# A change to a kernel

A Trainium2 kernel in raw Bass. Each change is traced through the code before it is run; then its result is given, and at the end why.

## The inputs

From the reference program:

~~~python
D_MODEL = 1024
BATCH = 1
SEQ = 1024
DEPTH = 2
GRID_W = 64
CTX_LEN = 256
HEAD_DIM = 64
GROUP_HEADS = 4
GROUP_WIDTH = GROUP_HEADS * HEAD_DIM
N_MIXERS = 4
MIX_WIDTH = N_MIXERS * GROUP_WIDTH
KV_HEADS = 2
KV_GROUPS = GROUP_HEADS // KV_HEADS
KV_WIDTH = KV_HEADS * HEAD_DIM
GDN_CONV = 3
GDN_CHUNK = 64
HGRN_CHUNK = 16
Q_BLOCK = 128
WINDOW = 128
ROPE_THETA = 10000.0
D_FF = 2816
FFN_CONV = 3
N_MOD = 6
EPS = 1e-6
NEG = -1e30
F32 = jnp.float32
IN_SIZES = (
    3 * GROUP_WIDTH,
    GROUP_WIDTH,
    2 * GROUP_HEADS,
    2 * GROUP_HEADS,
    GROUP_WIDTH,
    2 * KV_WIDTH,
    GROUP_WIDTH,
    2 * KV_WIDTH,
    GROUP_WIDTH,
    2 * GROUP_WIDTH,
    GROUP_WIDTH,
    GROUP_WIDTH,
)
IN_WIDTH = sum(IN_SIZES)
kernel_name = 'hybrid_parallel_heads_dit_block'
_drawn_inputs = setup_inputs
def setup_inputs(seed: int = 0) -> dict:
    key = jax.random.key(seed)
    ks = jax.random.split(key, 25)
    def normal(k, shape, scale):
        return jax.random.normal(k, shape, F32) * scale
    def gain(k, shape):
        return 1.0 + 0.05 * jax.random.normal(k, shape, F32)
    dt = jnp.exp(jax.random.uniform(ks[14], (DEPTH, 2, GROUP_HEADS), F32, math.log(1e-3), math.log(1e-1)))
    return {
        'x': normal(ks[0], (BATCH, SEQ, D_MODEL), 1.0),
        'c': normal(ks[1], (BATCH, D_MODEL), 1.0),
        'ctx': normal(ks[2], (BATCH, CTX_LEN, D_MODEL), 1.0),
        'c_ctx': normal(ks[3], (D_MODEL,), 1.0),
        'ada_w': normal(ks[4], (DEPTH, D_MODEL, N_MOD * D_MODEL), D_MODEL ** -0.5),
        'ada_b': normal(ks[5], (DEPTH, N_MOD * D_MODEL), 0.02),
        'norm_pre_mix': gain(ks[6], (DEPTH, D_MODEL)),
        'norm_post_mix': gain(ks[7], (DEPTH, D_MODEL)),
        'norm_pre_ffn': gain(ks[8], (DEPTH, D_MODEL)),
        'norm_post_ffn': gain(ks[9], (DEPTH, D_MODEL)),
        'w_in': normal(ks[10], (DEPTH, D_MODEL, IN_WIDTH), D_MODEL ** -0.5),
        'w_out': normal(ks[11], (DEPTH, MIX_WIDTH, D_MODEL), MIX_WIDTH ** -0.5),
        'gdn_conv_w': normal(ks[12], (DEPTH, GDN_CONV, 3 * GROUP_WIDTH), GDN_CONV ** -0.5),
        'gdn_a_log': jnp.log(jax.random.uniform(ks[13], (DEPTH, 2, GROUP_HEADS), F32, 1.0, 16.0)),
        'gdn_dt_bias': dt + jnp.log(-jnp.expm1(-dt)),
        'gdn_norm': gain(ks[15], (DEPTH, HEAD_DIM)),
        'attn_q_norm': gain(ks[16], (DEPTH, HEAD_DIM)),
        'attn_k_norm': gain(ks[17], (DEPTH, HEAD_DIM)),
        'swa_sink': normal(ks[18], (DEPTH, GROUP_HEADS), 0.5),
        'hgrn_lb_raw': normal(ks[19], (DEPTH, 2, GROUP_WIDTH), 0.5),
        'hgrn_norm': gain(ks[20], (DEPTH, HEAD_DIM)),
        'ffn_w_up': normal(ks[21], (DEPTH, D_MODEL, 2 * D_FF), D_MODEL ** -0.5),
        'ffn_conv_w': normal(ks[22], (DEPTH, FFN_CONV, 2 * D_FF), FFN_CONV ** -0.5),
        'ffn_conv_b': normal(ks[23], (DEPTH, 2 * D_FF), 0.02),
        'ffn_w_down': normal(ks[24], (DEPTH, D_FF, D_MODEL), D_FF ** -0.5),
    }
def setup_inputs(seed=0):
    import zlib
    import numpy as np
    out = dict(_drawn_inputs(seed))
    spreads = {}
    factors = {'gdn_norm': 2.953,
     'attn_q_norm': 8.0,
     'attn_k_norm': 8.0,
     'swa_sink': 59.076,
     'hgrn_lb_raw': 7.213,
     'hgrn_norm': 2.904,
     'ffn_conv_b': 4.096}
    for name, (base, spread) in spreads.items():
        noise = np.random.default_rng([zlib.crc32(name.encode()), seed]).standard_normal(out[name].shape)
        drawn = base * np.exp(spread * noise) if base else spread * noise
        out[name] = jnp.asarray(drawn.astype(out[name].dtype))
    for name, factor in factors.items():
        out[name] = (out[name] * factor).astype(out[name].dtype)
    return out
~~~

## The kernel

This version passes the check below. Parts that the changes do not touch are left out, as marked.

~~~python
from contextlib import ExitStack
import numpy as np
import concourse.bass as bass
from concourse import mybir
ALU = mybir.AluOpType
ACT = mybir.ActivationFunctionType
F32 = mybir.dt.float32
F32R = mybir.dt.float32r
U32 = mybir.dt.uint32
BF16 = mybir.dt.bfloat16
AX_X = mybir.AxisListType.X
P = 128
D_MODEL = 1024
SEQ = 1024
CTX = 256
T = SEQ + CTX
DEPTH = 2
# ... lines 18 to 22 left out
KF = D_FF // P
# ... lines 24 to 29 left out
T_HF, T_HI, T_BK, T_BV, T_CK, T_CV, T_GK, T_GV, T_GQ, T_Z, T_BQ, T_CQ, T_HQ, T_HG, T_BETA = (
# ... lines 31 to 33 left out
N_IN = 27
# ... lines 35 to 41 left out
V_FBIAS = V_FCONV + 3 * 2 * KF
V_GNORM = V_FBIAS + 2 * KF
V_QNORM = V_GNORM + 1
V_KNORM = V_QNORM + 1
V_HNORM = V_KNORM + 1
# ... lines 47 to 66 left out
C_BAND = C_PAIR + 2 * PAIRS * HD
C_COS = C_BAND + 3 * P
C_SIN = C_COS + SEQ
NC = C_SIN + SEQ
N_BASE = C_EYE
N_MIX = C_BAND
# ... lines 73 to 103 left out
class Chip:
    def __init__(self, nc):
        self.nc = nc
        self.count = 0
# ... lines 108 to 115 left out
    def twin(self, stack, name, shape):
        whole = self.sb(stack, name, shape)
        offset = self.nc.sbuf_base - 4 * int(np.prod(shape[1:]))
# ... lines 119 to 121 left out
    def sem(self, stack, name):
        return stack.enter_context(self.nc.semaphore(f"{name}_{self.count}"))
    def sems(self, stack, name, n):
        return [self.sem(stack, f"{name}{i}") for i in range(n)]
    def mark(self, name):
        if name not in self.lent:
            if len(self.lent) == len(self.marks):
                self.marks.append(Mark(self.sem(self.whole, f"mark{len(self.marks)}")))
            self.lent[name] = self.marks[len(self.lent)]
        return self.lent[name]
# ... lines 132 to 135 left out
    def vec(self, col, n=1):
        return self.vecs[:, col:col + n]
# ... lines 138 to 141 left out
class Mark:
    def __init__(self, sem):
        self.sem, self.base = sem, 0
    def at(self, n):
        return self.base + n
def load_phase(k, a):
    with k.phase() as st:
        own_a, vecs_dve, diff_act, own_v = (k.sem(st, s) for s in ("own_a", "vecs_dve", "diff_act", "own_v"))
        vecs_in, x_in = k.sem(st, "vecs_in"), k.sem(st, "x_in")
        with k.nc.Block() as block:
            @block.sync
            def _(sp):
                sp.dma_start(k.all_vecs[:, :, :], a["vecs"]).then_inc(vecs_in, 16)
                sp.dma_start(k.consts[:, :], a["consts"][:, 0:N_BASE]).then_inc(x_in, 16)
# ... lines 156 to 227 left out
    def __init__(self, k, st, n, m_shift, m_scale, sq, acc, r, ps, spill=None, ada=None):
# ... lines 229 to 394 left out
def input_projection_phase(k, a, layer):
    with k.phase() as st:
        w_hi = k.sb(st, "w_hi", [P, 2, KD, P], F32R)
        raw, w_lo = k.twin(st, "w_raw", [P, 2, KD, P])
        assert layer == 0 or k.nc.sbuf_base == k.factor_at
        out = k.sb(st, "rows", [P, 2, T])
# ... lines 401 to 426 left out
        def load(sp, s, tile):
            sp.wait_ge(w_free[s], 1)
            sp.sem_inc(w_free[s], -1)
            sp.dma_start(raw[:, s], a["w_in"][layer, tile]).then_inc(w_in[s], 16)
# ... lines 431 to 434 left out
        def round_weights(act, s):
            act.wait_ge(w_in[s], 16)
            act.sem_inc(w_in[s], -16)
            act.activation(w_hi[:, s], raw[:, s], ACT.Copy).then_inc(own_a, 1)
# ... lines 439 to 441 left out
        def rest_of_weights(dve, s):
            dve.wait_ge(hi_dve[s], 1)
            dve.sem_inc(hi_dve[s], -1)
            dve.tensor_tensor(w_lo[:, s], raw[:, s], w_hi[:, s].bitcast(F32), ALU.subtract).then_inc(own_v, 1)
# ... lines 446 to 453 left out
        def taps(dve, s, tile, n):
# ... lines 455 to 457 left out
            for lo, hi in conv_parts(n):
                dve.scalar_tensor_tensor(out[:, s, lo + 1:hi], x[:, lo:hi - 1], k.vec(V_GCONV + j), out[:, s, lo + 1:hi],
                                         ALU.mult, ALU.add).then_inc(tap_done.sem, 1)
            for e, (lo, hi) in enumerate(conv_parts(n)):
                dve.wait_ge(tap_done.sem, tap_done.at(first + e + 1))
                dve.scalar_tensor_tensor(out[:, s, lo:hi - 1], x[:, lo + 1:hi], k.vec(V_GCONV + 12 + j), out[:, s, lo:hi - 1],
# ... lines 464 to 472 left out
        def collect(act, s, tile, n, more=True, next_item=None, func=ACT.Copy):
# ... lines 474 to 476 left out
            if next_item is not None:
# ... lines 478 to 484 left out
            act.dma_start(k.rows[tile][:, 0:n], out[:, s, 0:n]).then_inc(out_free[s], 16)
            if more:
                round_weights(act, s)
        def collect_conv(act, s, tile, n, next_item):
# ... lines 489 to 495 left out
            act.activation(out[:, s, 0:n], ps[s][:, 0:n], ACT.Copy, scale=k.vec(V_GCONV + 6 + j)).then_inc(centre_done.sem, 1)
# ... lines 497 to 502 left out
            act.dma_start(k.rows[tile][:, 0:n], out[:, s, 0:n]).then_inc(out_free[s], 16)
        with k.nc.Block() as block:
            @block.sync
            def _(sp):
# ... lines 507 to 516 left out
                sp.dma_start(k.mix[:, 0:N_MIX - N_BASE], a["consts"][:, N_BASE:N_MIX]).then_inc(mix_in, 16)
# ... lines 518 to 564 left out
            def _(act):
# ... lines 566 to 583 left out
                for tile in range(T_GQ + 2, N_IN - 3):
                    func = ACT.Silu if tile in (T_Z, T_Z + 1, T_HQ, T_HQ + 1) else ACT.Copy
                    collect(act, 1 - tile % 2, tile, n_own, next_item=tile + 1, func=func)
                collect(act, 1, T_HG, n_own, more=False, next_item=T_HG + 1, func=ACT.Silu)
                collect(act, 0, T_HG + 1, n_own, more=False, func=ACT.Silu)
# ... lines 589 to 591 left out
                    act.wait_ge(ps_free[s], 1)
                    act.sem_inc(ps_free[s], -1)
                    act.wait_ge(out_free[s], 16)
                    act.sem_inc(out_free[s], -16)
        norm.close()
        centre_done.base += 6
        for m in (tap_done, side_done):
# ... lines 599 to 622 stand in the diff
                for s in range(2):
                    act.activation(sq[:, s, 0:n], o[:, s, 0:n], ACT.Square).then_inc(sq_done.sem, 1)
                for m, (s, lo, hi, sums) in enumerate(pieces):
                    act.wait_ge(sum_done.sem, sum_done.at(sums))
                    act.activation(r[:, s, lo:hi], ps[s][:, lo:hi], ACT.Ln, scale=1.0 / HD, bias=k.eps[:, 0:1]).then_inc(ln_done.sem, 1)
                    act.wait_ge(ln_done.sem, ln_done.at(m + 1))
                    act.activation(r[:, s, lo:hi], r[:, s, lo:hi], ACT.Exp, scale=-0.5).then_inc(root_done.sem, 1)
            @block.tensor
            def _(pe):
                for s in range(2):
                    pe.wait_ge(sq_done.sem, sq_done.at(s + 1))
                    for lo, w in SEGS[0:segments]:
                        pe.matmul(ps[s][:, lo:lo + w], k.const(C_BLK), sq[:, s, lo:lo + w], start=True, stop=True)\
# ... lines 636 to 645 stand in the diff
                    dve.wait_ge(gated_done.sem, gated_done.at(s + 1))
# ... lines 647 to 653 stand in the diff
def chunk_of(d, i):
    return (i + NT - CTX // P) % NT if d == 0 else NT - 1 - i
def gdn_rows_phase(k, qkv, bg):
    with k.phase() as st:
        sq = k.sb(st, "sq", [P, 4, T])
        ps = [k.banks(st, f"ps{s}", 3) for s in range(2)]
        factors = k.sb(st, "factors", [P, 4, T])
        r = [factors[:, j, :] for j in range(4)]
        rows_in, values_in, gates_copied = [k.mark(f"rows_in{j}") for j in range(4)], k.mark("values_in"), k.mark("gates_copied")
        sq_done, key_sq, sums_done, ln_done, root_done, unit_done, first_sum, first_ln = (
            k.mark(n) for n in "csq_done ckey_sq csums_done cln_done croot_done unit_done first_sum first_ln".split())
        with k.nc.Block() as block:
            @block.sync
            def _(sp):
                for j in range(2, 4):
                    sp.dma_start(qkv[:, j, :], k.rows[T_GDN[j]]).then_inc(rows_in[j].sem, 16)
                for j in range(4, 6):
                    sp.dma_start(qkv[:, j, :], k.rows[T_GDN[j]]).then_inc(values_in.sem, 16)
                sp.wait_ge(values_in.sem, values_in.at(32))
            @block.scalar
            def _(act):
                for j in range(2):
                    act.wait_ge(k.delta_ahead[j].sem, k.delta_ahead[j].at(16))
                    act.activation(sq[:, j, :], k.oT[:, j, :], ACT.Square).then_inc(sq_done.sem, 1)
                act.wait_ge(first_sum.sem, first_sum.at(1))
                act.activation(r[0][:, 0:512], ps[0][:, 0:512], ACT.Ln, bias=k.eps[:, 0:1]).then_inc(first_ln.sem, 1)
                for j in range(4):
                    lo = 0 if j else 512
                    act.wait_ge(sums_done.sem, sums_done.at(j + 1))
                    act.activation(r[j][:, lo:T], ps[j % 2][:, lo:T], ACT.Ln, bias=k.eps[:, 0:1]).then_inc(ln_done.sem, 1)
                    act.wait_ge(ln_done.sem, ln_done.at(j + 1))
                    if j == 0:
                        act.wait_ge(first_ln.sem, first_ln.at(1))
                    act.activation(r[j], r[j], ACT.Exp, scale=-0.5).then_inc(root_done.sem, 1)
            @block.vector
            def _(dve):
                def unit(j):
                    dve.wait_ge(root_done.sem, root_done.at(j + 1))
                    dve.wait_ge(k.delta_ahead[1].sem, k.delta_ahead[1].at(16))
                    dve.scalar_tensor_tensor(qkv[:, j, :], k.oT[:, j, :] if j < 2 else qkv[:, j, :], HD ** -0.5 if j < 2 else 1.0, r[j],
# ... lines 694 to 696 left out
                dve.tensor_copy(bg[:, :], k.delta.raw).then_inc(gates_copied.sem, 1)
# ... lines 698 to 707 left out
            def _(pe):
                for j in range(4):
                    if j < 2:
                        pe.wait_ge(sq_done.sem, sq_done.at(j + 1))
                    else:
                        pe.wait_ge(key_sq.sem, key_sq.at(j - 1))
                        pe.wait_ge(ln_done.sem, ln_done.at(j - 1))
# ... lines 715 to 726 left out
        for m in (sq_done, key_sq):
            m.base += 2
        for m in (sums_done, ln_done, root_done, unit_done):
            m.base += 4
def gdn_mixer_phase(k, qkv, bg_rows, out, with_ctx):
    with k.phase() as st:
# ... lines 733 to 753 left out
        after = k.sb(st, "after", [P, 2, NT, H])
# ... lines 755 to 777 left out
        bgt_turned, bgt_done, nb_done, sums_made, after_done, upto_done, turns_made, taken_act, taken_dve, small_done = (
            mk(n) for n in ("bgt_turned bgt_done nb_done sums_made after_done upto_done turns_made taken_act taken_dve "
                            "small_done").split())
        g_done, kk_done, nm_done, attn_done, nbd_done, m0_done, t0_done = (
            mk2(n) for n in "g_done kk_done nm_done attn_done nbd_done m0_done t0_done".split())
        d_done, dec_done, e_done, ecum_done = (mk(n) for n in "d_done dec_done e_done ecum_done".split())
        pair_done, pair_dve, pair_act, turn_done, turn_copied, x_done, ti_done, beta_done = (
            mk2(n) for n in "pair_done pair_dve pair_act turn_done turn_copied x_done ti_done beta_done".split())
        masked_done = [[mk(f"masked_done{d}{l}") for l in range(3)] for d in both]
        u_done, u_copied, ke_done, kd_done, qd_done = (
            mk2(n) for n in "u_done u_copied ke_done kd_done qd_done".split())
        w_done, w_copied, masks_done = mk("w_done"), mk("w_copied"), mk("masks_done")
        y_done, vn_done, z_done, o_begun, o_done, state_done = (
            mk2(n) for n in "y_done vn_done z_done o_begun o_done state_done".split())
# ... lines 792 to 804 left out
        def wants(c):
            return with_ctx or c < SEQ // P
# ... lines 807 to 1477 left out
def gdn_group(k, a, layer, with_ctx):
    with k.phase() as st:
        qkv = k.sb(st, "qkv", [P, 6, T])
        bg_rows = k.sb(st, "bg", [P, T])
        gdn_rows_phase(k, qkv, bg_rows[0:HD, :])
        gdn_mixer_phase(k, qkv, bg_rows, k.oT[:, 0:2, :], with_ctx)
# ... lines 1484 to 1495 stand in the diff
        faced_keys = k.sb(st, "faced_keys", [P, T])
        tots = [[[k.sb(st, f"tot{a}{d}{l}", [P, T >> l]) for l in range(1, PAIRS + 1)] for d in range(2)]
                for a in range(2)]
        attn = k.sb(st, "attn", [P, 2, 2, NT, HD])
        facing = k.sb(st, "facing", [P, PAIRS - 1, HD])
        vt = k.sb(st, "vt", [P, 2, NT, P])
        krt = [[f[:, 2 * d + a, :].rearrange("q (c m) -> q c m", m=P) for d in range(2)] for a in range(2)]
        states = [t.rearrange("q d (j m) -> q d j m", m=HD) for t in (raw[:, :, :], q)]
# ... lines 1504 to 1507 left out
        blocks = NT if with_ctx else SEQ // P
# ... lines 1509 to 1513 left out
        sig_done, rows_done, clear_done, masks_done, zero_done = (
            k.mark(m) for m in "sig_done rows_done clear_done masks_done zero_done".split())
        diag_in, started, queries_scaled, diag_done, diag_read, step_done, lv_done = (
            k.mark(m) for m in "diag_in started queries_scaled diag_done diag_read step_done lv_done".split())
        dve_merged, act_merged, turn_done, turn_taken, add_done, tots_done, chunk_part, gathered, out_done, out_added = (
            k.mark(m) for m in ("dve_merged act_merged turn_done turn_taken add_done tots_done chunk_part gathered out_done "
                             "out_added").split())
# ... lines 1521 to 1589 left out
        with k.nc.Block() as block:
            @block.sync
            def _(sp):
                for a in range(2):
                    for d in range(2):
                        if a:
                            sp.wait_ge(sig_done.sem, sig_done.at(d + 1))
                        sp.dma_start(raw[:, d, :], k.rows[T_HF + 2 * d + a]).then_inc(raw_in[d].sem, 16)
                    sp.dma_start(q[:, a, :], k.rows[T_HQ + a]).then_inc(q_in[a].sem, 16)
# ... lines 1599 to 1604 stand in the diff
                    u = 2 * d + a
                    act.wait_ge(raw_in[d].sem, raw_in[d].at(16 * (a + 1)))
                    act.activation(f[:, u, :], raw[:, d, :], ACT.Sigmoid)
                    act.activation(kk[:, a, d, :], raw[:, d, :], ACT.Sigmoid, scale=-1.0).then_inc(sig_done.sem, 1)
                def turns(first, place):
                    for g in range(3):
                        m = first + g
# ... lines 1612 to 1663 left out
            def _(dve):
                def rows(a):
# ... lines 1666 to 1729 left out
                def output(a, g):
                    c0, w = groups[g]
                    dve.wait_ge(out_done.sem, out_done.at(2 * a + g + 1))
# ... lines 1733 to 1748 left out
                rows(0)
# ... lines 1750 to 1813 left out
            def _(pe):
# ... lines 1815 to 1880 left out
                def from_states(a, g, d, last):
# ... lines 1882 to 1894 left out
                    if last:
                        mm.then_inc(out_done.sem, 1)
# ... lines 1897 to 1939 left out
        for m, count in ((sig_done, 4), (rows_done, 4), (clear_done, 1), (masks_done, 1), (zero_done, 1),
                         (diag_in, 4), (started, 2), (queries_scaled, 24), (diag_done, 2 * len(widths)), (diag_read, 2 * len(widths)),
                         (step_done, 24), (lv_done, 24), (dve_merged, 20), (act_merged, 4), (turn_done, 18),
                         (turn_taken, 18), (add_done, 8), (tots_done, 12), (chunk_part, 4), (gathered, 24), (out_done, 4), (out_added, 4), (wide_done, 2)):
            m.base += count
        for m in state_done:
            m.base += 38
def hgrn_group(k, with_ctx, ahead):
# ... lines 1948 to 1954 stand in the diff
        self.soft, self.lin, self.raw = (k.decay_place[0:HD, j, :] for j in range(3))
        self.used, self.g = slice(0, G_ROW + 2 * H), slice(G_ROW, G_ROW + 2 * H)
    def load(self, eng):
        k = self.k
        for j in range(2):
            eng.dma_start(k.oT[:, j, :], k.rows[T_GDN[j]]).then_inc(k.delta_ahead[j].sem, 16)
        eng.dma_start(self.raw, k.rows[T_BETA][0:HD]).then_inc(k.gates_ahead.sem, 16)
    def rope(self, dve, n, i):
# ... lines 1963 to 1976 left out
        elif (n, i) == (6, 3):
            dve.wait_ge(k.sum_ahead.sem, k.sum_ahead.at(1))
            dve.tensor_scalar(self.raw[self.g], self.lin[self.g], k.expa[self.g, 0:1], None, ALU.mult)\
                .then_inc(k.decay_ahead.sem, 1)
    def gates(self, act, n, i):
        k = self.k
        if (n, i) == (1, 3):
            act.wait_ge(k.gates_ahead.sem, k.gates_ahead.at(16))
            act.activation(self.lin[self.used], self.raw[self.used], ACT.Copy, scale=-1.0).then_inc(k.lin_ahead.sem, 1)
        elif (n, i) == (1, 4):
            act.wait_ge(k.lin_ahead.sem, k.lin_ahead.at(1))
            act.activation(self.lin[self.g], self.raw[self.g], ACT.Identity, bias=k.vecs[self.g, V_DTB:V_DTB + 1])\
# ... lines 1989 to 1995 left out
        elif (n, i) == (6, 3):
            act.wait_ge(k.sum_ahead.sem, k.sum_ahead.at(1))
            act.activation(self.raw[0:2 * H], self.lin[0:2 * H], ACT.Exp, scale=-1.0).then_inc(k.beta_ahead.sem, 1)
# ... lines 1999 to 2007 left out
class RowsAhead:
    def __init__(self, k, tiles, x, swapped, v):
        self.k, self.tiles, self.x, self.swapped, self.v = k, tiles, x, swapped, v
    def load(self, eng, tail=None):
        k = self.k
        for j in range(3):
            rows = k.rows[self.tiles[j]]
            if tail is not None and j == 2:
                tail.copies(eng)
            eng.dma_start(self.x[j], rows).then_inc(k.x_ahead[j].sem, 16)
            for e in range(2):
                eng.dma_start(self.swapped[j][e:P:2, 0:SEQ], rows[1 - e:P:2, 0:SEQ]).then_inc(k.swapped_ahead[j].sem, 16)
    def load_values(self, eng):
        eng.dma_start(self.v, self.k.rows[self.tiles[3]]).then_inc(self.k.v_ahead.sem, 16)
    def gates(self, act, n, i):
        pass
    def rope(self, dve, n, i):
# ... lines 2025 to 2027 left out
        cos, sin = k.table[:, 3 * P:3 * P + SEQ], k.table[:, 3 * P + SEQ:]
        x, swapped = self.x[j][:, 0:SEQ], self.swapped[j][:, 0:SEQ]
        if i == 3:
            dve.wait_ge(k.table_ahead.sem, k.table_ahead.at(16))
# ... lines 2032 to 2049 left out
def attention_rows_phase(k, rows, normed, extra, QA, QB, KA, KB, VO):
    with k.phase() as st:
        squares = k.sb(st, "squares", [P, 3, T]) if normed else None
        ps = [k.banks(st, f"ps{s}", 3) for s in range(2)]
        x, swapped, v = rows.x, rows.swapped, rows.v
        sq = [squares[:, j, :] for j in range(2)] if normed else None
        r = [extra[:, 1, :], extra[:, 2, :], squares[:, 2, :]] if normed else None
        sq_done, sums_done, ln_done, root_done, sin_done, cos_done, context_done, added, roped = (
            k.mark(n) for n in "sq_done sums_done ln_done root_done sin_done cos_done context_done added roped".split())
        vt_done, vo_done, hi_done, lo_dve, dup_in, zero_done = (
            k.mark(n) for n in "vt_done vo_done hi_done lo_dve dup_in zero_done".split())
        cos, sin = k.table[:, 3 * P:3 * P + SEQ], k.table[:, 3 * P + SEQ:]
# ... lines 2062 to 2072 left out
        with k.nc.Block() as block:
            @block.sync
            def _(sp):
                if normed:
                    rows.load_values(sp)
# ... lines 2078 to 2087 left out
            def _(act):
                def square(j):
# ... lines 2090 to 2092 left out
                    act.activation(sq[j % 2], x[j], ACT.Square).then_inc(sq_done.sem, 1)
                def factor(j):
                    act.wait_ge(sums_done.sem, sums_done.at(j + 1))
                    act.activation(r[j], ps[j % 2][:, 0:T], ACT.Ln, scale=1.0 / HD, bias=k.eps[:, 0:1])\
                        .then_inc(ln_done.sem, 1)
                    act.wait_ge(ln_done.sem, ln_done.at(j + 1))
                    act.activation(r[j], r[j], ACT.Exp, scale=-0.5).then_inc(root_done.sem, 1)
# ... lines 2100 to 2105 left out
                def context(j):
                    act.wait_ge(sq_done.sem, sq_done.at(j + 1))
                    act.activation(x[j][:, SEQ:T], x[j][:, SEQ:T], ACT.Copy, scale=k.vec(gains[j])).then_inc(context_done.sem, 1)
# ... lines 2109 to 2126 left out
            def _(dve):
                def partner(j):
                    dve.wait_ge(k.table_ahead.sem, k.table_ahead.at(16))
# ... lines 2130 to 2132 left out
                def itself(j):
                    dve.wait_ge(sq_done.sem, sq_done.at(j + 1))
                    dve.scalar_tensor_tensor(x[j][:, 0:SEQ], x[j][:, 0:SEQ], k.vec(gains[j]), cos, ALU.mult, ALU.mult)\
                        .then_inc(cos_done.sem, 1)
                def together(j):
                    dve.wait_ge(sin_done.sem, sin_done.at(j + 1))
                    dve.wait_ge(cos_done.sem, cos_done.at(j + 1))
                    dve.tensor_tensor(x[j][:, 0:SEQ], x[j][:, 0:SEQ], swapped[j][:, 0:SEQ], ALU.add).then_inc(added.sem, 1)
                def over_norm(j):
                    dve.wait_ge(added.sem, added.at(j + 1))
                    dve.wait_ge(context_done.sem, context_done.at(j + 1))
                    dve.wait_ge(root_done.sem, root_done.at(j + 1))
# ... lines 2145 to 2202 left out
            def _(pe):
                def sums(j):
                    pe.wait_ge(sq_done.sem, sq_done.at(j + 1))
                    if j == 2:
                        pe.wait_ge(ln_done.sem, ln_done.at(1))
# ... lines 2208 to 2211 left out
                if normed:
# ... lines 2213 to 2215 left out
                    pe.wait_ge(ln_done.sem, ln_done.at(2))
# ... lines 2217 to 2298 left out
def attention_phase(k, QA, QB, KA, KB, VO, oT_tile, window, with_ctx, ahead=None, tail=None):
    with k.phase() as st:
# ... lines 2301 to 2313 left out
        masks_in, s1_done, max_done, neg_done, mrow_done, mhi_done, mlo_done, sink_done, s2_done, prob_done, \
            pv_done, den_done, share_done, out_done = (k.mark(n) for n in names)
        blocks = query_blocks(window, with_ctx)
        count = len(blocks)
# ... lines 2318 to 2339 left out
        with k.nc.Block() as block:
# ... lines 2341 to 2348 left out
            def _(pe):
# ... lines 2350 to 2399 left out
                def values(n, i):
                    g, u = blocks[n].g, first_unit[n] + i
                    if i == 0 and n >= 2:
                        pe.wait_ge(out_done.sem, out_done.at(n - 1))
# ... lines 2404 to 2421 left out
                for n in range(count):
                    last = len(blocks[n].units) - 1
                    for i in range(last + 1):
                        if i < last:
                            products(n, i + 1)
                        elif n + 1 < count:
# ... lines 2428 to 2434 left out
            def _(act):
# ... lines 2436 to 2443 left out
                def rows(n):
# ... lines 2445 to 2458 left out
                def inverse(n):
# ... lines 2460 to 2462 left out
                    else:
                        act.wait_ge(pv_done.sem, pv_done.at(first_unit[n + 1]))
                        if n >= 2:
                            act.wait_ge(out_done.sem, out_done.at(n - 1))
# ... lines 2467 to 2471 left out
                act.activation(masks[:, 1:3, :],
                               k.table[:, 0:3 * P].rearrange("p (m f) -> p m f", f=P)[:, 0:3:2, :], ACT.Copy)\
                    .then_inc(masks_in.sem, 1)
                act.preload_act_table_set("natural_log_exp_and_others")
                rows(0)
                exponential(0, 0)
                for n in range(count):
                    last = len(blocks[n].units) - 1
                    for i in range(last + 1):
                        if i < last:
                            exponential(n, i + 1)
                        elif n + 1 < count:
                            exponential(n + 1, 0)
                        if rows_after(n, i):
                            rows(n + 1)
                        if n and i == 0:
                            inverse(n - 1)
                        ahead.gates(act, n, i)
                        if tail is not None:
                            tail.rounded(act, n, i)
                inverse(count - 1)
            @block.vector
            def _(dve):
# ... lines 2495 to 2511 left out
                def rows(n):
# ... lines 2513 to 2526 left out
                def output(n):
                    b = blocks[n]
                    dve.wait_ge(share_done.sem, share_done.at(n + 1))
                    for e, h in enumerate(b.heads):
                        at = slice(e * b.width, (e + 1) * b.width)
                        ins = dve.tensor_tensor(
                            k.oT[HD * (h % 2):HD * (h % 2 + 1), oT_tile + b.g, b.first:b.first + b.width],
                            outs[n % 2][0:HD, at], share[:, n % 2, at], ALU.mult)
                    ins.then_inc(out_done.sem, 1)
# ... lines 2536 to 2540 left out
                rows(0)
                for p in range(2, 4) if window else range(1):
                    maximum(1, p)
                for n in range(count):
                    for i in range(len(blocks[n].units)):
                        for m, p in maxima_after(n, i):
                            maximum(m, p)
                        if rows_after(n, i):
                            rows(n + 1)
# ... lines 2550 to 2553 left out
                        ahead.rope(dve, n, i)
                        if tail is not None:
                            tail.rests(dve, n, i)
                denominator(count - 1)
                output(count - 1)
                dve.wait_ge(out_done.sem, out_done.at(count))
        for m in (mrow_done, mhi_done, mlo_done, neg_done, log_done, share_done, out_done):
            m.base += count
        for m in (s1_done, max_done):
            m.base += 4 * count
        for m in (s2_done, prob_done, pv_done):
            m.base += first_unit[count]
        if window:
            for m in (sink_done, den_done):
                m.base += count
        masks_in.base += 1
# ... lines 2570 to 2577 stand in the diff
        KA, KB = (k.sb(st, n, [P, 2, T], F32R) for n in ("KA", "KB"))
        VO = k.sb(st, "VO", [P, 2, NT, P])
        assert k.nc.sbuf_base == k.table_at
        k.sb(st, "trig_place", [P, NC - N_MIX])
        extra = k.sb(st, "extra", [P, 3, T])
        full = full_rows(k, extra[:, 0, :])
        window = RowsAhead(k, (T_CK, T_CQ, T_CQ + 1, T_CV), [k.oT[:, t, :] for t in (0, 1, 4)],
                           [k.oT[:, 5, :], extra[:, 0, :], extra[:, 1, :]], extra[:, 2, :])
        attention_rows_phase(k, full, True, extra, QA, QB, KA, KB, VO)
        tail = LastQueries(k, full.x[2], QA, QB)
        attention_phase(k, QA, QB, KA, KB, VO, 2, False, with_ctx, window, tail)
# ... lines 2589 to 2592 left out
        attention_phase(k, QA, QB, KA, KB, VO, 4, True, with_ctx, k.delta)
        k.table_ahead.base += 16
class Refresh:
# ... lines 2596 to 2602 left out
    names = ("sq1_done acc1_done sum1_done ln1_done r1_done scaled x_added sq2_done acc2_done sum2_done ln2_done r2_done "
             "h_done hi_done lo_done").split()
    def mark(self, name):
        return self.k.mark(name)
    def mod(self, m, s, t):
        c = 1 if self.segs[s][0] >= SEQ else 0
# ... lines 2609 to 2612 left out
    def square1(self, act, s, p, src):
        w = self.segs[s][1]
        sq1_done, acc1_done, sum1_done = (self.mark(m) for m in "sq1_done acc1_done sum1_done".split())
# ... lines 2616 to 2641 left out
    def ln1(self, act, s):
        w = self.segs[s][1]
        sum1_done, ln1_done, scaled = (self.mark(m) for m in "sum1_done ln1_done scaled".split())
# ... lines 2645 to 2667 left out
    def square2(self, act, s, p):
        w, t = self.segs[s][1], self.orders[s][p]
        x_added, sq2_done, acc2_done, sum2_done = (self.mark(m) for m in "x_added sq2_done acc2_done sum2_done".split())
# ... lines 2671 to 2699 left out
    def ln2(self, act, s):
        w = self.segs[s][1]
        sum2_done, ln2_done, h_done = (self.mark(m) for m in "sum2_done ln2_done h_done".split())
# ... lines 2703 to 2734 left out
def segment_products(pe, place, w, rhs, cols, n_k, wait=None):
    for t in range(n_k):
        if wait is not None:
# ... lines 2738 to 2742 left out
def mix_out_ffn_phase(k, a, layer, n):
    with k.phase() as st:
# ... lines 2745 to 2764 left out
        def over(name, shape, offset, dt=F32):
# ... lines 2766 to 2795 left out
        w_hi_done, w_lo_done, o_hi_done, o_lo_done, out_done, evicted, spilled = (
# ... lines 2797 to 2833 left out
        def close_layer(sp):
            for t in tiles:
                sp.dma_start(k.h[:, t, 0:n], k.x_dram[:, t, 0:n]).then_inc(x_back.sem, 16)
            if layer == DEPTH - 1:
                for t in tiles:
                    wait_closed(sp, t)
                    sp.dma_start(a["out"][:, t, :], k.xT[:, t, 0:SEQ]).then_inc(stored.sem, 16)
# ... lines 2841 to 2846 left out
        def sync_group(sp, j, first=False, last=False):
# ... lines 2848 to 2911 left out
        def round_down(act, hi=wd_hi, raw=wd_raw):
            for u in range(FG):
                act.wait_ge(wd_in[u], 16)
                act.sem_inc(wd_in[u], -16)
                act.activation(hi[:, u], raw[:, u], ACT.Copy).then_inc(own["act"], 1)
# ... lines 2917 to 3085 left out
        with k.nc.Block() as block:
            @block.sync
            def _(sp):
# ... lines 3089 to 3091 left out
                for j, (t, before) in enumerate(loads):
                    if j >= 12 and j % 4 == 0:
                        spill(j // 4 - 3)
                    if before is not None:
                        sp.wait_ge(out_done.sem, out_done.at(before + 1))
# ... lines 3097 to 3100 left out
                sp.wait_ge(out_done.sem, out_done.at(end - 3))
# ... lines 3102 to 3104 left out
                sp.wait_ge(out_done.sem, out_done.at(end))
# ... lines 3106 to 3114 left out
            def _(pe):
                for i, (s, p, t) in enumerate(instances):
# ... lines 3117 to 3121 left out
                    segment_products(pe, place_of(i), (w_hi[t % 4], w_lo[t % 4]), (k.hi, k.o_lo), cols(s), KD,
                                     halves if p == 0 else None).then_inc(out_done.sem, 1)
# ... lines 3124 to 3152 left out
            def _(act):
                def round_o(s, t):
                    act.activation(k.hi[:, t, cols(s)], k.oT[:, t, cols(s)], ACT.Copy).then_inc(o_hi_done.sem, 1)
                def evict(i):
                    s, p, t = instances[i]
                    act.wait_ge(out_done.sem, out_done.at(i + 1))
# ... lines 3159 to 3227 left out
            def _(dve):
                def rest_o(s, t):
                    dve.wait_ge(o_hi_done.sem, o_hi_done.at(8 * s + t + 1))
                    dve.tensor_tensor(k.o_lo[:, t, cols(s)], k.oT[:, t, cols(s)], k.hi[:, t, cols(s)].bitcast(F32),
# ... lines 3232 to 3246 left out
                for i, (s, p, t) in enumerate(instances):
# ... lines 3248 to 3250 left out
                    if s and p == 1:
                        dve.wait_ge(evicted.sem, evicted.at(8 * s))
                        dve.wait_ge(out_done.sem, out_done.at(8 * s))
# ... lines 3254 to 3273 left out
                dve.wait_ge(out_done.sem, out_done.at(end))
# ... lines 3275 to 3351 left out
        for m in (x_back, stored):
            m.base += 16 * KD if m is x_back or layer == DEPTH - 1 else 0
        for m, count in ((x_closed, KD - len(by_pool)), (x_closed_pool, len(by_pool)), (fmod_done, KD), (f_done, KD), (fsq_done, KD), (facc_done, KD - 3), (fsum_done, 1), (fln_done, 1),
                         (froot_done, 1), (fscaled, KD)):
            m.base += count
        if layer < DEPTH - 1:
            for m, count in ((xsq_done, KD), (xpart_done, KD), (xln_done, 1), (xroot_done, 1)):
                m.base += count
        for m, count in ((w_hi_done, len(loads)), (w_lo_done, len(loads)), (o_hi_done, end), (o_lo_done, end),
                         (out_done, end), (evicted, end), (spilled, 16 * (last + 1))):
            m.base += count
def build(nc, a):
    k = Chip(nc)
    with ExitStack() as st:
        k.whole = st
        k.rows = nc.dram_tensor("rows", (N_IN, P, T), F32).ap()
        k.x_dram = nc.dram_tensor("x_spilled", (P, KD, T), F32).ap()
        k.consts = k.sb(st, "consts", [P, N_BASE])
        k.all_vecs = k.sb(st, "vecs", [P, DEPTH, NV])
        k.ada_b = k.sb(st, "ada_b", [P, N_BLOCKS])
        k.all_mods = k.sb(st, "mods", [P, N_BLOCKS, 2])
        k.eps = k.sb(st, "eps", [P, 1])
        k.dots = k.sb(st, "dots", [P, 2, 2])
        k.cond = k.sb(st, "cond_cols", [P, KD, 2])
        k.out_ahead = Mark(k.sem(st, "out_ahead"))
# ... lines 3377 to 3382 stand in the diff
                "gates_ahead lin_ahead minus_ahead less_ahead plus_ahead exp_ahead log_ahead sum_ahead decay_ahead "
                "beta_ahead").split())
        k.tail_hi, k.tail_lo, k.tail_dup = (Mark(k.sem(st, m)) for m in "tail_hi tail_lo tail_dup".split())
        k.x_tiles = [Mark(k.sem(st, f"x_tile{t}")) for t in range(KD)]
        k.all_lb = k.sb(st, "lb", [P, DEPTH, 8])
        k.all_expa = k.sb(st, "expa", [P, DEPTH, 1])
        k.all_sink = k.sb(st, "sink", [P, DEPTH, H])
# ... lines 3390 to 3392 left out
        for layer in range(DEPTH):
            with_ctx = layer < DEPTH - 1
            n = T if with_ctx else SEQ
            k.vecs, k.lb, k.expa, k.sink = (t[:, layer, :] for t in (k.all_vecs, k.all_lb, k.all_expa, k.all_sink))
            k.mods = k.all_mods[:, layer * N_MOD * KD:(layer + 1) * N_MOD * KD, :]
            with ExitStack() as trunk:
                k.count += 1
                k.oT, k.o_lo = k.h, k.lo = k.twin(trunk, "h_whole", [P, KD, T])
                if layer == 0:
                    k.table_at = k.nc.sbuf_base + 4 * T * (2 * H + 6)
                    k.table = k.nc.alloc_sbuf_tensor_at("trig", [P, NC - N_MIX], F32, offset=k.table_at)
                with ExitStack() as mixers:
                    k.mix = k.sb(mixers, "mix", [P, max(N_MIX - N_BASE, 2 * D_MODEL)], side="right")
                    with ExitStack() as inner:
                        k.hi = k.sb(inner, "h_hi", [P, KD, T], F32R)
                        input_projection_phase(k, a, layer)
                    hgrn_group(k, with_ctx, lambda sp: load_attention_ahead(k, a, sp))
                    attention_groups(k, a, with_ctx)
                    gdn_group(k, a, layer, with_ctx)
                with ExitStack() as inner:
                    k.count += 1
                    k.hi = k.sb(inner, "h_hi", [P, KD, T], F32R)
                    mix_out_ffn_phase(k, a, layer, n)
def layouts(x, c, ctx, c_ctx, ada_w, ada_b, norm_pre_mix, norm_post_mix, norm_pre_ffn, norm_post_ffn,
# ... lines 3417 to 3435 left out
    for l in range(DEPTH):
        w = w_in[l]
        qkv_z, beta, a, rest = w[:, :1024], w[:, 1024:1032], w[:, 1032:1040], w[:, 1040:].copy()
        for at in (0, 512):
# ... lines 3440 to 3446 left out
        for col, vec in ((V_PRE_MIX, norm_pre_mix), (V_POST_MIX, norm_post_mix), (V_PRE_FFN, norm_pre_ffn),
                         (V_POST_FFN, norm_post_ffn)):
            v[:, col:col + KD] = cols(vec[l])
# ... lines 3450 to 3452 left out
        for col, vec in ((V_GNORM, gdn_norm), (V_QNORM, attn_q_norm), (V_KNORM, attn_k_norm), (V_HNORM, hgrn_norm)):
            v[:HD, col] = vec[l]
            v[HD:, col] = vec[l]
# ... lines 3456 to 3466 left out
    out["consts"] = constants()
    return {n: np.ascontiguousarray(v) for n, v in out.items()}
def kernel(**inputs):
# ... lines 3470 to 3475 left out
    aps["out"] = nc.dram_tensor("out_0_dram", (P, KD, SEQ), F32, kind="ExternalOutput").ap()
# ... lines 3477 to 3479 left out
    return got.transpose(1, 0, 2).reshape(D_MODEL, SEQ).T.reshape(1, SEQ, D_MODEL)
~~~

## The check

Each version is built for the chip and then run in the instruction-level simulator with its race detector on. The run must end, and the outputs must be finite and agree with the reference within bounds. A version can fail by a data race, a semaphore race, a deadlock, NaN or inf, wrong values, a read of memory that it has not written, or a refusal by the build. The simulator fills memory that was never written with NaN and refuses most reads of bytes that still belong to an earlier tile.

## Change 1, to the kernel above

~~~diff
--- before.py
+++ after.py
@@ -599,24 +599,27 @@
             m.base += sum(len(conv_parts(rows_of(t))) for t in range(T_GK, T_GQ + 2))
 def conv_parts(n):
     return [(0, SEQ)] + ([(SEQ, n)] if n > SEQ else [])
-def gate_phase(k, o, oT_tile, z_tile, gain_col, n, ahead=None):
+def gate_phase(k, o, oT_tile, z_tile, gain_col, n, ahead, z_loaded):
     with k.phase() as st:
+        z_at = k.nc.sbuf_base
         z = k.sb(st, "z", [P, 2, T])
+        assert not z_loaded or z_at == k.z_at
         sq = k.sb(st, "sq", [P, 2, T])
         r = k.sb(st, "r", [P, 2, T])
         gated = k.sb(st, "gated", [P, 2, T])
         ps = [k.banks(st, f"ps{s}", 3) for s in range(2)]
-        z_in, sq_done, sum_done, ln_done, root_done, gain_done, gated_done, closed = (
-            k.mark(m) for m in "z_in sq_done sum_done ln_done root_done gain_done gated_done closed".split())
+        z_in = k.z_ahead if z_loaded else k.mark("z_in")
+        sq_done, sum_done, ln_done, root_done, gain_done, gated_done, closed = (
+            k.mark(m) for m in "sq_done sum_done ln_done root_done gain_done gated_done closed".split())
         segments = 2 if n == SEQ else 3
         pieces = [(0, 0, 512, 1), (0, 512, n, segments), (1, 0, n, 2 * segments)]
         with k.nc.Block() as block:
             @block.sync
             def _(sp):
-                for s in range(2):
-                    sp.dma_start(z[:, s, 0:n], k.rows[z_tile + s][:, 0:n]).then_inc(z_in.sem, 16)
-                if ahead is not None:
-                    ahead(sp)
+                if not z_loaded:
+                    for s in range(2):
+                        sp.dma_start(z[:, s, 0:n], k.rows[z_tile + s][:, 0:n]).then_inc(z_in.sem, 16)
+                ahead(sp)
                 sp.wait_ge(z_in.sem, z_in.at(32))
             @block.scalar
             def _(act):
@@ -636,10 +639,16 @@
                             .then_inc(sum_done.sem, 1)
             @block.vector
             def _(dve):
-                for s in range(2):
-                    dve.tensor_scalar(gated[:, s, 0:n], o[:, s, 0:n], k.vec(gain_col), None, ALU.mult).then_inc(gain_done.sem, 1)
-                dve.wait_ge(z_in.sem, z_in.at(32))
-                for s in range(2):
+                if z_loaded:
+                    dve.wait_ge(z_in.sem, z_in.at(32))
+                    for s in range(2):
+                        dve.scalar_tensor_tensor(gated[:, s, 0:n], o[:, s, 0:n], k.vec(gain_col), z[:, s, 0:n], ALU.mult, ALU.mult)\
+                            .then_inc(gated_done.sem, 1)
+                else:
+                    for s in range(2):
+                        dve.tensor_scalar(gated[:, s, 0:n], o[:, s, 0:n], k.vec(gain_col), None, ALU.mult).then_inc(gain_done.sem, 1)
+                    dve.wait_ge(z_in.sem, z_in.at(32))
+                for s in range(0 if z_loaded else 2):
                     dve.wait_ge(gain_done.sem, gain_done.at(s + 1))
                     dve.tensor_tensor(gated[:, s, 0:n], gated[:, s, 0:n], z[:, s, 0:n], ALU.mult).then_inc(gated_done.sem, 1)
                 for s in range(2):
@@ -647,7 +656,7 @@
                     dve.wait_ge(root_done.sem, root_done.at(s + 2))
                     dve.tensor_tensor(k.oT[:, oT_tile + s, 0:n], gated[:, s, 0:n], r[:, s, 0:n], ALU.mult).then_inc(closed.sem, 1)
                 dve.wait_ge(closed.sem, closed.at(2))
-        for m, count in ((sq_done, 2), (sum_done, 2 * segments), (ln_done, 3), (root_done, 3), (gain_done, 2), (gated_done, 2),
+        for m, count in ((sq_done, 2), (sum_done, 2 * segments), (ln_done, 3), (root_done, 3), (gain_done, 0 if z_loaded else 2), (gated_done, 2),
                          (closed, 2)):
             m.base += count
         z_in.base += 32
@@ -1484,12 +1493,13 @@
     k.out_first = k.nc.alloc_sbuf_tensor_at(f"out_first_{k.count}", [P, KD, P], F32, offset=OUT_FIRST_AT)
     def first_out_tile(sp):
         sp.dma_start(k.out_first[:, :, :], a["w_out"][layer, 0]).then_inc(k.out_ahead.sem, 16)
-    gate_phase(k, k.oT[:, 0:2, :], 0, T_Z, V_GNORM, T if with_ctx else SEQ, first_out_tile)
+    gate_phase(k, k.oT[:, 0:2, :], 0, T_Z, V_GNORM, T if with_ctx else SEQ, first_out_tile, False)
 def hgrn_mixer_phase(k, o, with_ctx):
     with k.phase() as st:
         f, q, v = k.oT[:, 0:4, :], k.oT[:, 4:6, :], k.oT[:, 6:8, :]
         chunks = 2 * NT
         row = chunks * P + HD
+        k.z_at = k.nc.sbuf_base
         raw = k.sb(st, "raw", [P, 2, T])
         kk = k.sb(st, "kk", [P, 2, 2, T])
         qp = k.sb(st, "qp", [P, 2, row])
@@ -1599,6 +1609,9 @@
                     sp.dma_start(v[:, a, :], k.rows[T_HI + a]).then_inc(v_in[a].sem, 16)
                 for a in range(2):
                     sp.wait_ge(v_in[a].sem, v_in[a].at(16))
+                sp.wait_ge(out_done.sem, out_done.at(2))
+                for a in range(2):
+                    sp.dma_start(raw[:, a, 0:n], k.rows[T_HG + a][:, 0:n]).then_inc(k.z_ahead.sem, 16)
             @block.scalar
             def _(act):
                 def gates(a, d):
@@ -1948,7 +1961,7 @@
     with k.phase() as st:
         o = k.sb(st, "mixed_h", [P, 1, 2, T])
         hgrn_mixer_phase(k, o[:, 0], with_ctx)
-        gate_phase(k, o[:, 0], 6, T_HG, V_HNORM, T if with_ctx else SEQ, ahead)
+        gate_phase(k, o[:, 0], 6, T_HG, V_HNORM, T if with_ctx else SEQ, ahead, True)
 class DeltaQueriesAhead:
     def __init__(self, k):
         self.k = k
@@ -2570,8 +2583,8 @@
 def full_rows(k, v):
     return RowsAhead(k, (T_BK, T_BQ, T_BQ + 1, T_BV), [k.oT[:, t, :] for t in (0, 1, 4)], [k.oT[:, t, :] for t in (2, 3, 5)], v)
 def load_attention_ahead(k, a, sp):
+    sp.dma_start(k.table[:, :], a["consts"][:, N_MIX:NC]).then_inc(k.table_ahead.sem, 16)
     full_rows(k, None).load(sp)
-    sp.dma_start(k.table[:, :], a["consts"][:, N_MIX:NC]).then_inc(k.table_ahead.sem, 16)
 def attention_groups(k, a, with_ctx):
     with k.phase() as st:
         QA, QB = (k.sb(st, n, [P, H, T], F32R) for n in ("QA", "QB"))
@@ -3377,6 +3390,7 @@
         k.delta_ahead = [Mark(k.sem(st, f"delta_ahead{j}")) for j in range(2)]
         k.x_ahead, k.swapped_ahead = ([Mark(k.sem(st, f"{m}{j}")) for j in range(3)] for m in ("x_ahead", "swapped_ahead"))
         k.v_ahead, k.table_ahead = Mark(k.sem(st, "v_ahead")), Mark(k.sem(st, "table_ahead"))
+        k.z_ahead = Mark(k.sem(st, "z_ahead"))
         k.sin_ahead, k.cos_ahead, k.roped_ahead = (Mark(k.sem(st, m)) for m in "sin_ahead cos_ahead roped_ahead".split())
         k.gates_ahead, k.lin_ahead, k.minus_ahead, k.less_ahead, k.plus_ahead, k.exp_ahead, k.log_ahead, k.sum_ahead, \
             k.decay_ahead, k.beta_ahead = (Mark(k.sem(st, m)) for m in (
~~~

### Trace

1. Diff, in order.
   - `gate_phase` takes `ahead, z_loaded`. It records `z_at`, allocates `z`, and asserts `z_at == k.z_at` when loaded.
   - `z_in` becomes `k.z_ahead` or a lent mark. The `z` loads are skipped when loaded, and `ahead(sp)` becomes unconditional.
   - The vector block gets one fused `scalar_tensor_tensor` per s on the loaded path. `gain_done` advances by 0 or 2.
   - The GDN call passes `False`.
   - `hgrn_mixer_phase` stores `k.z_at` before `raw`. Its sync block waits `out_done.at(2)` and loads T_HG rows into `raw`.
   - The HGRN call passes `True`.
   - `load_attention_ahead` issues the table DMA first.
   - `build` adds the semaphore `z_ahead`.

2. Address. `hgrn_group` allocates `o`, then enters the mixer phase, whose first printed allocation after `k.z_at = k.nc.sbuf_base` is `raw`, [P, 2, T]. That phase closes and `gate_phase` opens with `o` still held. It reads `sbuf_base` and allocates `z` with the same shape and dtype. Both bases are the end of `o`, so the assert holds and `raw[:, a, 0:n]` lands exactly on `z[:, a, 0:n]`. For GDN, `not z_loaded` ends the assert early.

3. Does anything overwrite those bytes between the phases? `sq`, `r` and `gated` come after `z`. The bytes from the end of `oT` hold o (2T), z (2T), sq (2T), r (2T) and gated (2T) words, 10T in all. `k.table_at` is 14T words past the same base, so the table load misses them. `full_rows` writes only `k.oT` tiles 0 to 5. `z` itself is written by nobody in the gate phase, so the loaded data survives.

4. Is `z` a read of unwritten memory under its new name? The bytes are physically written by the DMA. The DMA is issued while `raw` is live and awaited under `k.z_ahead` before `z` is read. `z` gets no write of its own, so its content depends on the physical address, and step 2 fixes that. Whether the simulator would treat a released name's bytes as foreign is not shown by any printed line. In raw code no tile-release instruction is printed between the two phases.

5. Is `raw` free at `out_done.at(2)`? `raw` has two lives.
   - First it holds gate inputs: a=0 and then a=1, the latter loaded after `sig_done.at(d + 1)`.
   - Then `states = [... for t in (raw[:, :, :], q)]` makes it the state store for a=0, 20 blocks of 64 columns per direction.
   - `q` serves a=1.

   The DVE output waits `out_done.at(2 * a + g + 1)`: (0,0)→1, (0,1)→2, (1,0)→3, (1,1)→4. The phase adds 4 to the base. Thus value 2 means both column groups of a=0 are finished, while a=1 works from `q`.

6. Are all PE reads of `raw` finished at that value? The increment is on the last matmul of the group (`if last: mm.then_inc(out_done.sem, 1)`). The Trainium skill's TensorE page says matmuls start and complete in program order, so every earlier state read has completed. The state writers precede the PE reads, because a matmul on the last state needs the chain that made it. The ScalarE reads of a=1 gate inputs in `raw` must precede the state writes over the same bytes, so they are also behind this wait transitively. With two context chunks first in each direction, the last states of the chain are the ones used for image chunks, so no late unread state remains when `with_ctx` is false. Any further alias of `raw` would be in the mixer's left-out lines. The printed aliases end here.

7. Could the new wait block? It is the last wait in the sync block. Its earlier loads (raw, q, v) are already issued before it. PE needs nothing that sync issues later, so `out_done` reaches 2 without help, and no cycle forms.

8. Is `n` bound in `hgrn_mixer_phase`? The signature has only `with_ctx`, while `blocks = NT if with_ctx else SEQ // P` is printed and its neighbours are left out. The printed mark generators there run over `m`, as in `gate_phase`, where `n` is a parameter; this suits an existing local `n` but does not show it. The deciding line is left out. If n is the gate's n (1280, then 1024), the load covers exactly what is read.

9. Is T_HG in DRAM ready? `collect(act, 1, T_HG, ...)` and `collect(act, 0, T_HG + 1, ...)` store through `out_free`. The projection phase then waits `out_free[s]` for 16 before its block ends. The mixer begins afterwards, so the reads are ordered.

10. Semaphore values. `k.z_ahead` starts at base 0. The two DMAs add 32, and sync and vector wait `at(32)`, the full count for both, so no partial completion can satisfy it. Then `z_in.base += 32` on the same object, so layer 1 waits for 64. The object is not in the lent pool, so the name change between phases does not touch it. Lent marks in HGRN's gate shift by one position. Each `Mark` carries its own base, and the list updates that same object. `gain_done` gets no increments and no base change there, so its count agrees. In GDN it gets 2 and 2. The total of hardware semaphores in use cannot be formed from the printed lines; growth is one.

11. Vector path when loaded. After `z_in.at(32)`, for s=0 and 1: gated = (o · gain) · z, with increments of `gated_done` to 1 and 2. The following loop is `range(0)`, so there is no wait on `gain_done` left behind. The last loop waits `gated_done.at(s + 1)` and `root_done.at(s + 2)` and multiplies by r. The factors match the old ones. The operands are SBUF fp32 tensors with a [P, 1] pointer scalar, all starting at partition 0, so the quadrant warning in the VectorE page does not apply. ScalarE reads `o` concurrently with DVE, both only reading. The old path keeps its order: two gains, the wait, two products.

12. Table DMA moved first. Its destination and source are the same, in the same phase and with the same semaphore. Does a reader infer the table from the row loads' completion? Attention's `partner` waits `k.table_ahead.at(16)`, and the window's rope waits it too. `x_ahead` and `swapped_ahead` keep their own semaphores. The Trainium skill says same-queue DMAs are not ordered, and no printed wait assumed they were. The table bytes were free at the start of the gate phase before as well, since the mixer's block had closed.

13. Weighing. No printed line gives a fault. The riskiest access is the T_HG load into `raw` while the mixer still runs. It is closed by `sp.wait_ge(out_done.sem, out_done.at(2))` together with `states` moving to `q` for a=1. The residual risks are a hidden user of `raw` in the left-out mixer lines (a data race), an unbound `n` (a refused build) and the carry of bytes under the name `z`. The forecast is that the version passes.

Verdict before the run: it passes the check (chance of passing: 84 in 100).

### Result

The version read memory that it had not written, or went out of bounds.

~~~text
RuntimeError: Attempt to read data for sbuf tensor z_6 (id: 64) accessed memory that's potentially conflicting with
  - raw_5 (line 115, 
~~~

## Trying a fix

The message names a read through sbuf tensor z_6 (id 64) of memory that conflicts with raw_5; its text is cut after "line 115,". The changed mixer issues `sp.dma_start(raw[:, a, 0:n], ...)` under `raw`. That phase closes, and `gate_phase` allocates `z` over the same bytes. With `z_loaded` no instruction writes through `z`, so the fused vector line is the first access through it and meets bytes still belonging to `raw`. Step 4 left open this point, and the assert on `z_at` compares addresses only. Skipping the old `z` load set the fault off. The repair here gives the loader and reader one allocation living across both phases. Allocating it in `hgrn_group`, right behind `o`, keeps the printed placement and the early load. The GDN call still writes its own `z`.

~~~diff
--- before.py
+++ after.py
@@ -602,7 +602,5 @@
 def gate_phase(k, o, oT_tile, z_tile, gain_col, n, ahead, z_loaded):
     with k.phase() as st:
-        z_at = k.nc.sbuf_base
-        z = k.sb(st, "z", [P, 2, T])
-        assert not z_loaded or z_at == k.z_at
+        z = k.gate_rows if z_loaded else k.sb(st, "z", [P, 2, T])
         sq = k.sb(st, "sq", [P, 2, T])
         r = k.sb(st, "r", [P, 2, T])
@@ -1500,6 +1498,5 @@
         chunks = 2 * NT
         row = chunks * P + HD
-        k.z_at = k.nc.sbuf_base
-        raw = k.sb(st, "raw", [P, 2, T])
+        raw = k.gate_rows
         kk = k.sb(st, "kk", [P, 2, 2, T])
         qp = k.sb(st, "qp", [P, 2, row])
@@ -1961,4 +1958,5 @@
     with k.phase() as st:
         o = k.sb(st, "mixed_h", [P, 1, 2, T])
+        k.gate_rows = k.sb(st, "gate_rows", [P, 2, T])
         hgrn_mixer_phase(k, o[:, 0], with_ctx)
         gate_phase(k, o[:, 0], 6, T_HG, V_HNORM, T if with_ctx else SEQ, ahead, True)
~~~

Mixer and gate now use the same live tensor, so the read meets bytes written through its own allocation. Space does not grow: the 2T words move one scope out, at the same place behind `o`, and `z` takes none on the loaded path. Semaphore counts stay. The remaining risk is a fault that the stopped run hid, such as a left-out user of `raw` racing the early load, or one in layer 1. That risk looks modest. Chance of passing: 88 in 100.

The patched version passed the check.

The run confirms that one allocation, `gate_rows`, for the load and the read ends the refusal, and it shows no second fault behind it. It was not run on a chip. The patch only quiets the check: bytes, placement, waits and the early load of the T_HG rows stay as they were, and no order is added. Nothing of the change is given up except the assert on `k.z_at`, which one shared tensor makes needless.

## Why change 1 failed

The rule is the check's own: it refuses most reads of bytes that still belong to an earlier tile, and it goes by the tensor, not by the address alone. Before the change the gate's sync block loaded `z` through `z` itself, inside the phase that reads it, so writer and reader shared one handle.

By the code, the chip would get the same bytes after the same semaphore count, so this failure is the checker's objection only; not run.

The trace in hindsight. Step 4 went wrong. It asked exactly the right question, then answered that "`z` gets no write of its own, so its content depends on the physical address", and that no printed line shows whether a released name's bytes count as foreign. The check's description says that most reads of bytes still belonging to an earlier tile are refused, and `raw` is such a tile once `z` is allocated.

The kernel also prints the pattern that avoids this. `k.table` comes from `alloc_sbuf_tensor_at`, is loaded and read through that one handle, and `trig_place` merely reserves its space under `assert k.nc.sbuf_base == k.table_at`. Setting the new `raw` and `z` pair beside it shows the missing shared handle. Step 13 listed the name as a residual risk but ranked the load's timing above it, and its sentence that no printed line gives a fault falls with step 4.

Step 6 claims "transitively" that the ScalarE reads of the a=1 inputs precede the state writes, yet quotes no wait for it. The patched version keeps that early load and passed, so the run shows no race there. The address work of steps 2 and 3 (2T, 10T and 14T words) holds.

To carry over. When a change loads data in one phase for a tensor allocated in the next, equal addresses and a full semaphore wait are not enough for this checker: check that the write and the first read go through the same tensor handle.
